# A change to a kernel

A Trainium2 kernel in Tile. Each change is traced through the code before it is run; then its result is given, and at the end why.

## The inputs

From the reference program:

~~~python
D_MODEL = 1024
BATCH = 1
SEQ = 128
DEPTH = 2
DEC_BATCH = 1
DEC_SEQ = 1024
PAST_LEN = 256
GRID_W = 64
RET_H = 4
RET_DK = 64
RET_DV = 64
RET_W = RET_H * RET_DV
DIFF_H = 4
DIFF_DH = 64
DIFF_DV = 2 * DIFF_DH
DIFF_W = DIFF_H * DIFF_DV
HG_H = 4
HG_DK = 64
HG_DV = 64
HG_W = HG_H * HG_DV
MIX_W = RET_W + DIFF_W + HG_W
SPLIT_SIZES = (RET_H * RET_DK, RET_H * RET_DK, RET_W, RET_W,
               DIFF_H * 2 * DIFF_DH, DIFF_H * 2 * DIFF_DH, DIFF_W, DIFF_W,
               HG_H * HG_DK, HG_H * HG_DK, HG_H * HG_DK, HG_W, HG_W)
IN_W = sum(SPLIT_SIZES)
RET_CHUNK = 64
HG_CHUNK = 32
QBLOCK = 128
ROPE_BASE = 10000.0
EPS = 1e-6
kernel_name = 'hybrid_diffusion_parallel_heads_step'
_drawn_inputs = setup_inputs
def setup_inputs(seed: int = 0) -> dict:
    key = jax.random.key(seed)
    ks = jax.random.split(key, 20)
    f32 = jnp.float32
    nrm = lambda k, shape: jax.random.normal(k, shape, f32)
    ret_base = jnp.log(2.0 ** (5.0 + jnp.arange(RET_H, dtype=f32)) - 1.0)
    return {
        'x_prompt': nrm(ks[0], (BATCH, SEQ, D_MODEL)),
        'x_sample': nrm(ks[1], (DEC_BATCH, DEC_SEQ, D_MODEL)),
        'c': nrm(ks[2], (DEC_BATCH, D_MODEL)),
        'c_ctx': nrm(ks[3], (D_MODEL,)),
        'cache_diff_k': nrm(ks[4], (DEC_BATCH, DEPTH, PAST_LEN, DIFF_H, 2, DIFF_DH)),
        'cache_diff_v': nrm(ks[5], (DEC_BATCH, DEPTH, PAST_LEN, DIFF_H, DIFF_DV)),
        'state_ret_fwd': 0.3 * nrm(ks[6], (DEC_BATCH, DEPTH, RET_H, RET_DK, RET_DV)),
        'state_ret_bwd': 0.3 * nrm(ks[7], (DEC_BATCH, DEPTH, RET_H, RET_DK, RET_DV)),
        'state_hgrn_fwd': 0.3 * nrm(ks[8], (DEC_BATCH, DEPTH, HG_H, HG_DK, HG_DV)),
        'state_hgrn_bwd': 0.3 * nrm(ks[9], (DEC_BATCH, DEPTH, HG_H, HG_DK, HG_DV)),
        'norm_g': 1.0 + 0.02 * nrm(ks[10], (DEPTH, D_MODEL)),
        'w_ada': 0.5 * D_MODEL ** -0.5 * nrm(ks[11], (DEPTH, D_MODEL, 3 * D_MODEL)),
        'b_ada': 0.02 * nrm(ks[12], (DEPTH, 3 * D_MODEL)),
        'w_in': D_MODEL ** -0.5 * nrm(ks[13], (DEPTH, D_MODEL, IN_W)),
        'w_out': MIX_W ** -0.5 * nrm(ks[14], (DEPTH, MIX_W, D_MODEL)),
        'ret_decay_logit': ret_base[None, None, :] + 0.1 * nrm(ks[15], (DEPTH, 2, RET_H)),
        'diff_qn_g': 1.0 + 0.02 * nrm(ks[16], (DEPTH, DIFF_DH)),
        'diff_kn_g': 1.0 + 0.02 * nrm(ks[17], (DEPTH, DIFF_DH)),
        'diff_lambda': 0.1 * nrm(ks[18], (DEPTH, 4, DIFF_DH)),
        'hgrn_lb_logit': 1.0 + 0.1 * nrm(ks[19], (DEPTH, HG_W)),
    }
def setup_inputs(seed=0):
    import zlib
    import numpy as np
    out = dict(_drawn_inputs(seed))
    spreads = {}
    factors = {'cache_diff_k': 3.21,
     'cache_diff_v': 2.875,
     'state_ret_fwd': 8.0,
     'state_ret_bwd': 8.0,
     'state_hgrn_fwd': 61.018,
     'state_hgrn_bwd': 56.8,
     'diff_qn_g': 23.644,
     'diff_kn_g': 7.919,
     'diff_lambda': 2.717}
    for name, (base, spread) in spreads.items():
        noise = np.random.default_rng([zlib.crc32(name.encode()), seed]).standard_normal(out[name].shape)
        drawn = base * np.exp(spread * noise) if base else spread * noise
        out[name] = jnp.asarray(drawn.astype(out[name].dtype))
    for name, factor in factors.items():
        out[name] = (out[name] * factor).astype(out[name].dtype)
    return out
~~~

## The kernel

This version passes the check below. Parts that the changes do not touch are left out, as marked.

~~~python
import heapq
import math
import re
from contextlib import ExitStack, contextmanager
import concourse.bacc as bacc
import concourse.bass as bass
import concourse.tile as tile
from concourse import mybir
from concourse._compat import with_exitstack
from concourse.masks import make_identity
F32 = mybir.dt.float32
F32R = mybir.dt.float32r
# ... lines 13 to 15 left out
AX = mybir.AxisListType
MUL, ADD, SUB, MIN, MAX = ALU.mult, ALU.add, ALU.subtract, ALU.min, ALU.max
P = 128
D = 1024
KT = D // P
NL = 8
NT = NL + 1
CTX = NL
DEPTH = 2
# ... lines 25 to 27 left out
NKEY = 1280
NKT = NT + 2
EB = 4
TW = NT * P
QTB = 2
# ... lines 33 to 39 stand in the diff
ACT_MOD = (3,)
XEARLY = 3
ACT_M = (1, 0)
DSTEP = 2
LOADS = ("x0 x1 x2 a0", "W x3 x4 x5 x6 x7 x8 a1")
RA = 3
AW = 256
ADO = 1
AD_TILES = {"rt1": (0, 4, 8), "gt0": (2, 6), "wo0": (0, 2, 4, 6, 8), "wo1": (1, 3, 5, 7)}
ZB = 3
LO_DVE = {"hv": 2, "hg": 2, "rt": 2, "gt": 2, "wo": 2}
GT = 3
NG = NT // GT
GW = GT * P
# ... lines 54 to 63 left out
):
    nc = tc.nc
    pool = lambda name, bufs, space=None: ctx.enter_context(
        tc.tile_pool(name=name, bufs=bufs, **({"space": space} if space else {})))
    const = pool("const", 1)
    lay = pool("lay", 1)
    htp = pool("ht", NG)
    wp = pool("wp", 5)
    rawp = pool("raw", 3)
    evp = pool("ev", 2)
    smp = pool("sm", 8)
    scope = {}
    psd = pool("psd", 2, bass.MemoryType.PSUM)
# ... lines 77 to 87 stand in the diff
    def buf(tag, width, bufs):
        return scope["pool"].tile([P, width], F32, tag=tag, name=tag, bufs=bufs)
    def r(ap):
        return ap.bitcast(F32R)
    def small(w, who):
        if "boot" in scope:
# ... lines 94 to 104 stand in the diff
        nc.scalar.copy(r(hi), src)
        (eng or nc.gpsimd).tensor_tensor(out=r(lo), in0=src, in1=hi, op=SUB)
    def rstd(ss, w, inv, who):
        v = small(w, who)
        nc.vector.tensor_scalar(out=v, in0=ss, scalar1=inv, scalar2=EPS, op0=MUL, op1=ADD)
        y = small(w, who)
        nc.scalar.activation(out=y, in_=v, func=AF.Ln)
        nc.scalar.activation(out=y, in_=y, func=AF.Exp, scale=-0.5)
        t = small(w, who)
        nc.vector.tensor_tensor(out=t, in0=y, in1=y, op=MUL)
        nc.vector.scalar_tensor_tensor(out=t, in0=t, scalar=-0.5, in1=v, op0=MUL, op1=MUL)
        o = small(w, who)
        nc.vector.scalar_tensor_tensor(out=o, in0=t, scalar=1.5, in1=y, op0=ADD, op1=MUL)
        return o
    def sigmoid(out, src, tmp=None):
        tmp = out if tmp is None else tmp
        nc.scalar.activation(out=tmp, in_=src, func=AF.Abs)
        nc.scalar.activation(out=tmp, in_=tmp, func=AF.Exp, scale=-1.0)
        nc.scalar.activation(out=tmp, in_=tmp, func=AF.Ln, bias=1.0)
        nc.vector.scalar_tensor_tensor(out=out, in0=src, scalar=0.0, in1=tmp, op0=MIN, op1=SUB)
        nc.scalar.activation(out=out, in_=out, func=AF.Exp)
    boot = scratch("boot")
    boot.__enter__()
    scope["boot"] = True
    nc.scalar.preload_act_table_set("natural_log_exp_and_others")
    ident = const.tile([P, P], F32, name="ident")
    make_identity(nc, ident)
    def as_columns(name, sources):
# ... lines 133 to 138 left out
        pt = psum_t()
        nc.tensor.transpose(pt[:, 0:n], rows[0:n, :], ident[0:n, 0:n])
        cols = const.tile([P, n], F32, name=name)
        nc.vector.tensor_copy(cols, pt[:, 0:n])
# ... lines 143 to 165 left out
        q = 32 * ((2 * kt + bank + kt // 2) % 4)
        nc.tensor.matmul(ps[q:q + 32, 0:w.shape[1]], lhsT=scd[:, kt], rhs=w, start=(kt < 4), stop=(kt >= 4),
                         tile_position=(0, q), skip_group_check=True)
    def ada_columns(l, j0, rows, n):
        if "boot" in scope:
            pt = scope["k"].tile([P, 512], F32, tag="k", name="pk")
        else:
            pt = psd.tile([P, 512], F32, tag="d", name="pd")
        for j in range(n // P):
            nc.tensor.matmul(pt[:, 2 * j:2 * j + 2], lhsT=rows[:, j * P:(j + 1) * P], rhs=sel, start=True, stop=True)
        if l not in mods:
            mods[l] = const.tile([P, 3 * KT, 2], F32, name=f"mod{l}")
        nc.vector.tensor_copy(mods[l][:, j0:j0 + n // P].rearrange("p a b -> p (a b)"), pt[:, 0:n // P * 2])
    def ada_finish(l, k=slice(0, KT)):
        mod, n = mods[l], k.stop - k.start
# ... lines 181 to 183 left out
        nc.vector.tensor_tensor(out=B, in0=mod[:, k], in1=bc(bcol[:, l, 0, k].unsqueeze(2), [P, n, 2]), op=ADD)
        nc.vector.tensor_tensor(out=A, in0=mod[:, k.start + KT:k.stop + KT],
# ... lines 186 to 188 left out
    def ada_load(lw, c0):
        w = buf("adw", KT * AW, scope["adw"]).rearrange("p (k n) -> p k n", k=KT)
        nc.sync.dma_start(w, w_ada[lw, :, c0:c0 + AW].rearrange("(k p) n -> p k n", p=P))
        return w
    def gate_finish(lw):
# ... lines 194 to 196 left out
        pt = psum_t()
        nc.tensor.transpose(pt[0:2 * KT, 0:P], g.rearrange("p k c -> p (k c)"), ident)
        rows = buf("osq", 512, 1)[0:2 * KT, 0:P]
        nc.scalar.copy(rows, pt[0:2 * KT, 0:P])
        gate_dram[lw] = dram.tile([KT * 2, P], F32, name=f"gd{lw}")
        nc.sync.dma_start(gate_dram[lw], rows)
    def ada_block(lw, c0, w):
        ps = psd.tile([P, 512], F32, tag="d", name="pd")
        for kt in range(KT):
            ada_matmul(ps, kt, 0, w[:, kt])
        rows = buf("osq", 512, 1)[:, 0:AW]
        nc.scalar.copy(rows, ps[:, 0:AW])
        ada_columns(lw, c0 // P, rows, AW)
        if c0 + AW == 2 * D:
            ada_finish(lw)
        elif c0 + AW == 3 * D:
            gate_finish(lw)
    def modulation(lw, starts, bufs):
        scope["adw"] = bufs
        starts, ahead = list(starts), []
        while starts or ahead:
            while starts and len(ahead) < bufs:
                ahead.append((starts[0], ada_load(lw, starts.pop(0))))
            yield
            ada_block(lw, *ahead.pop(0))
    def ada_half(half, raws):
        H = D // 2
        banks = [psum_s() for _ in range(2)]
        for kt in range(KT):
            for b, ps in enumerate(banks):
                ada_matmul(ps, kt, b, raws[kt][:, b * H:(b + 1) * H])
        for b, ps in enumerate(banks):
# ... lines 229 to 234 left out
    GATE_BLOCKS = [(0, 3), (3, 6), (6, 8)]
    OUT_BLOCKS = [(0, 384), (384, 768), (768, 1024)]
    def runs(starts):
        out = []
        for i, c0 in enumerate(starts):
            if out and out[-1][1] + out[-1][2] == c0:
                out[-1][2] += P
            else:
                out.append([i * P, c0, P])
        return out
    def block_source(l, blk):
        kind, i = blk
        if kind == "wo":
# ... lines 248 to 250 left out
        if kind == "gt":
            k0, k1 = GATE_BLOCKS[i]
            rs = runs(GATE_COLS[k0:k1])
            return (k1 - k0) * P, lambda kp: [(o, w[kp * 256:(kp + 1) * 256, c0:c0 + n]) for o, c0, n in rs]
        if kind == "hv":
            return 256, lambda kp: [(0, w[kp * 256:(kp + 1) * 256, 3840:4096])]
        base, step = {"hg": (3072, 256), "at": (1024, 512), "rt": (0, 256)}[kind]
        return 384, lambda kp: [(a * P, w[kp * 256:(kp + 1) * 256, base + a * step + i * P:base + a * step + (i + 1) * P])
                                for a in range(3)]
    def load_weights(l, blk):
        out = []
        n, source = block_source(l, blk)
        for kp in range(4):
            raw = rawp.tile([P, 2, WN], F32, tag="raw", name="raw")
# ... lines 265 to 268 left out
            eng = nc.vector if kp % 2 < LO_DVE.get(blk[0], 0) else nc.gpsimd
            eng.tensor_tensor(out=r(w[:, 1, :, 0:n]), in0=raw[:, :, 0:n], in1=w[:, 0, :, 0:n], op=SUB)
            out.append(w)
        return n, out
    def dense_t(ps, hTg, weights, a):
        n, ws = weights
        for kt in range(KT):
            w = ws[kt // 2]
            wh, wl = r(w[:, 0, kt % 2, a * P:(a + 1) * P]), r(w[:, 1, kt % 2, a * P:(a + 1) * P])
            xh, xl = r(hTg[:, kt, 0]), r(hTg[:, kt, 1])
            nc.tensor.matmul(ps, lhsT=wh, rhs=xh, start=(kt == 0), stop=False)
            nc.tensor.matmul(ps, lhsT=wh, rhs=xl, start=False, stop=False)
            nc.tensor.matmul(ps, lhsT=wl, rhs=xh, start=False, stop=(kt == KT - 1))
            if kt % DSTEP == DSTEP - 1 and kt < KT - 1:
                yield
    def dense(hT, weights, kts=range(KT)):
        n, ws = weights
        ps = psd.tile([P, 512], F32, tag="d", name="pd")
        for kt in kts:
            w = ws[kt // 2]
            wh, wl = r(w[:, 0, kt % 2, 0:n]), r(w[:, 1, kt % 2, 0:n])
            xh, xl = r(hT[:, kt, 0, :]), r(hT[:, kt, 1, :])
            nc.tensor.matmul(ps[:, 0:n], lhsT=xh, rhs=wh, start=(kt == kts[0]), stop=False)
            nc.tensor.matmul(ps[:, 0:n], lhsT=xh, rhs=wl, start=False, stop=False)
            nc.tensor.matmul(ps[:, 0:n], lhsT=xl, rhs=wh, start=False, stop=(kt == kts[-1]))
        return ps
    def token_slot(tiles, t):
        g, i = divmod(t, GT)
        if i == 0:
            tiles[g] = htp.tile([P, KT, 2, GW], F32, tag="hT", name="hT")
        return tiles[g][:, :, :, i * P:(i + 1) * P]
    def inverse_rms(x, who="h"):
        sq = buf("nsq", D, 1)
        ss = small(1, who)
        nc.scalar.activation(out=sq, in_=x, func=AF.Square, accum_out=ss)
# ... lines 304 to 308 left out
    def make_hT(l, t, x, hTs):
# ... lines 310 to 312 left out
        for hf in range(2):
            ps = psum_t()
# ... lines 315 to 317 left out
            for j in range(4):
                kt = 4 * hf + j
                Ak, Bk = A_col[l][:, kt, cond:cond + 1], B_col[l][:, kt, cond:cond + 1]
                if j < ACT_M[l]:
                    nc.scalar.activation(out=sq[:, kt * P:(kt + 1) * P], in_=ps[:, j * P:(j + 1) * P], func=AF.Identity,
                                         scale=Ak, bias=Bk)
# ... lines 324 to 348 left out
    def epilogue_attn(l, h, t, ps, gq, kd):
# ... lines 350 to 365 left out
        for m in range(2):
            nc.scalar.activation(out=zv[:, m], in_=src[:, m], func=AF.Copy, scale=rs[:, m:m + 1])
            nc.scalar.activation(out=kd4[:, m], in_=bc(src[:, 2 + m].unsqueeze(1), [P, 2, 64]), func=AF.Copy,
                                 scale=rs[:, 2 + m:3 + m])
# ... lines 370 to 387 left out
    def epilogue_hgrn_v(l, t, ps, part=None):
        z = evp.tile([P, 384], F32, tag="z", name="z", bufs=ZB)
        if part is None:
            nc.vector.tensor_copy(z[:, 0:256], ps[:, 0:256])
        else:
            nc.vector.tensor_tensor(out=z[:, 0:256], in0=ps[:, 0:256], in1=part, op=ADD)
        spill_out((l, "hv"), t, z[:, 0:256], 256)
    def epilogue_gate(l, i, t, ps):
        k0, k1 = GATE_BLOCKS[i]
        n = (k1 - k0) * P
        z = evp.tile([P, 384], F32, tag="z", name="z", bufs=ZB)
        sigmoid(z[:, 0:n], ps[:, 0:n])
        nc.vector.tensor_tensor(out=z[:, 0:n], in0=z[:, 0:n], in1=ps[:, 0:n], op=MUL)
        if i == 0:
            gates[t] = dram.tile([P, D], F32, name=f"gt{l}_{t}")
        nc.sync.dma_start(gates[t][:, k0 * P:k1 * P], z[:, 0:n])
    mixed, gates, mix = {}, {}, {}
    def mixed_out(l, t, kt, src):
        if l not in mixed:
            mixed[l] = dram.tile([NT, P, D], F32, name=f"mx{l}")
# ... lines 408 to 414 left out
    def make_mT(t, g, m, mTs):
        mT = token_slot(mTs, t)
        for hf in range(2):
            c = slice(hf * 512, (hf + 1) * 512)
            nc.gpsimd.tensor_tensor(out=g[:, c], in0=g[:, c], in1=m[:, c], op=MUL)
            pt = psum_t()
            for j in range(4):
                o = (4 * hf + j) * P
                nc.tensor.transpose(pt[:, j * P:(j + 1) * P], g[:, o:o + P], ident)
# ... lines 424 to 430 stand in the diff
                nc.tensor.transpose(pt[:, o:o + P], kd[:, (2 * a + m) * P:(2 * a + m + 1) * P], ident)
        dst, p2 = kst[:, :, j * P:(j + n) * P], pt[:, 0:2 * n * P].rearrange("p (m n) -> p m n", m=2)
        nc.scalar.copy(r(dst), p2)
        nc.vector.tensor_tensor(out=r(dst[64:128]), in0=p2[64:128], in1=dst[64:128], op=SUB)
    def attn_keys(l, h):
        kst = buf("kst", 2 * NKT * P, 2).rearrange("p (m n) -> p m n", m=2)
# ... lines 437 to 441 left out
        transposed_keys(kst, NT, 2, kd)
        return kst
    def attn_mixer(l, h, kst, nlam, lam_init):
# ... lines 445 to 455 left out
        def queries(i):
# ... lines 457 to 460 left out
            pt = psum_t()
            for m in range(2):
                nc.tensor.transpose(pt[:, m * P:(m + 1) * P], qd[:, m * P:(m + 1) * P], ident)
            qT = buf("qT", 512, QTB).rearrange("p (m a n) -> p m a n", m=2, a=2)
            hi_lo(qT[:, :, 0], qT[:, :, 1], pt[:, 0:256].rearrange("p (m n) -> p m n", m=2), nc.vector)
            return qT
        def scores(i, qT, r1):
            nk = NKEY if i < CTX else P
# ... lines 469 to 485 stand in the diff
            w2 = small(1, "s")
            nc.vector.scalar_tensor_tensor(out=w2, in0=r1[:, 1:2], scalar=s[:, 0:1], in1=nlam, op0=MUL, op1=MUL)
            nc.vector.scalar_tensor_tensor(out=e[0][:, 0:nk], in0=e[1][:, 0:nk], scalar=w2[:, 0:1],
                                           in1=e[0][:, 0:nk], op0=MUL, op1=ADD)
            return e[0]
        def values(tiles, us, r1):
            nq = len(tiles)
            W = nq * P
# ... lines 494 to 500 stand in the diff
                for a, j in enumerate(js):
                    for b, u in enumerate(us):
                        nc.tensor.transpose(pt[:, a * W + b * P:a * W + (b + 1) * P], u[:, j * P:(j + 1) * P], ident)
                m = len(js) * W
                wt = buf("wt", 1024, 2).rearrange("p (a n) -> p a n", a=2)
                nc.scalar.copy(r(wt[:, 0, 0:m]), pt[:, 0:m])
                nc.vector.tensor_tensor(out=r(wt[:, 1, 0:m]), in0=pt[:, 0:m], in1=wt[:, 0, 0:m], op=SUB)
                for a, j in enumerate(js):
                    Vh, Vl = (v[:, tks[j] * P:(tks[j] + 1) * P] for v in (vh, vl))
                    wh, wl = r(wt[:, 0, a * W:(a + 1) * W]), r(wt[:, 1, a * W:(a + 1) * W])
                    nc.tensor.matmul(po[:, 0:W], lhsT=r(Vh), rhs=wh, start=(j == 0), stop=False)
                    nc.tensor.matmul(po[:, 0:W], lhsT=r(Vh), rhs=wl, start=False, stop=False)
                    nc.tensor.matmul(po[:, 0:W], lhsT=r(Vl), rhs=wh, start=False, stop=(j == nj - 1))
            ou = buf("ou", 512, 1)
            oT = ou[:, 0:256]
            nc.scalar.copy(oT[:, 0:W], po[:, 0:W])
            pt = psum_t()
            for b in range(nq):
                nc.tensor.transpose(pt[:, b * P:(b + 1) * P], oT[:, b * P:(b + 1) * P], ident)
            ss = small(2, "v")
            for b in range(nq):
                nc.scalar.activation(out=oT[:, b * P:(b + 1) * P], in_=pt[:, b * P:(b + 1) * P], func=AF.Square, scale=r1[:, b, 0:1],
                                     accum_out=ss[:, b:b + 1])
            y = rstd(ss[:, 0:nq], nq, 1.0 / P, "v")
            nc.vector.scalar_tensor_tensor(out=y, in0=y, scalar=1.0 - lam_init, in1=r1[:, 0:nq, 0], op0=MUL, op1=MUL)
            md = ou[:, 256:512].rearrange("p (b n) -> p b n", b=2)
            nc.vector.tensor_tensor(out=md[:, 0:nq], in0=pt[:, 0:W].rearrange("p (b n) -> p b n", b=nq),
                                    in1=bc(y.unsqueeze(2), [P, nq, P]), op=MUL)
            mixed_out(l, tiles[0], 2 + h, md[:, 0:nq])
        order = (CTX, 0, 1, 2, 3, 4, 5, 6, 7)
        qTs = {t: queries(t) for t in order[0:2]}
        pending = None
        for tiles in ((CTX,), (0, 1), (2, 3), (4, 5), (6, 7)):
            r1 = small(4, "r").rearrange("p (b m) -> p b m", m=2)
            us = []
            for b, t in enumerate(tiles):
                us.append(scores(t, qTs.pop(t), r1[:, b]))
                ahead = order.index(t) + 2
                if ahead < NT:
                    qTs[order[ahead]] = queries(order[ahead])
# ... lines 541 to 550 stand in the diff
            pt = psum_s()
            for i in range(GT):
                nc.tensor.matmul(pt[:, i * P:(i + 1) * P], lhsT=K[pr, i * P:(i + 1) * P], rhs=qview(pr, i),
                                 start=True, stop=True)
            dst(hh, pt[:, 0:GW])
    def block_products(n, shift, kview, qview):
        pw = psum_w()
# ... lines 558 to 564 left out
    def state_updates(g, ktok, v):
        ps = psum_t()
# ... lines 567 to 573 left out
        U = buf("U", GW, 3).rearrange("p (d t n) -> p d t n", d=2, t=GT)
        nc.scalar.copy(U.rearrange("p d t n -> p (d t n)"), ps[:, 0:GW])
        return U
    def recurrence_outputs(l, p, kt, U, dec, QQ, A, v, init, outs):
        S = buf("S", 2 * NL * P, 1).rearrange("p (d t n) -> p d t n", d=2, t=NL)
        nc.gpsimd.memset(S, 0.0)
        for d in range(2):
            for hh in range(2):
                pr = slice(64 * hh, 64 * hh + 64)
                nc.sync.dma_start(S[pr, d, 0 if d == 0 else NL - 1, pr], init[d][0, l, 2 * p + hh])
# ... lines 584 to 636 left out
    def ret_tables(lg, lgc):
# ... lines 638 to 643 left out
        DT = tu[:, 0:512].rearrange("p (h n) -> p h n", h=4)
        qtab = tu[:, 512:1024].rearrange("p (a d n) -> p a d n", a=2, d=2)
        for h in range(4):
            nc.scalar.activation(out=ee[:, 0:P], in_=rel, func=AF.Exp, scale=lg[:, h:h + 1])
            nc.scalar.activation(out=ee[:, P:2 * P], in_=rel, func=AF.Exp, scale=lg[:, 4 + h:5 + h])
            nc.vector.scalar_tensor_tensor(out=ee[:, 0:P], in0=ee[:, 0:P], scalar=0.125, in1=up_, op0=MUL, op1=MUL)
            nc.vector.scalar_tensor_tensor(out=DT[:, h], in0=ee[:, P:2 * P], scalar=0.125, in1=lo_, op0=MUL, op1=MUL)
            nc.vector.tensor_tensor(out=DT[:, h], in0=DT[:, h], in1=ee[:, 0:P], op=ADD)
        for p in range(2):
            for d in range(2):
                nc.scalar.activation(out=qtab[:, p, d], in_=tpos[d], func=AF.Exp, scale=lgc[:, p, d:d + 1])
        return DT, qtab
    def ret_mixer(l, p, tab, DT, qtab):
        lg, lgc, kdec, sdec = tab
        v = load_v((l, "rt", p), 256)
        U, QQ, A = [], [], []
        for g in range(NG):
            pts = [psum_t() for _ in range(2)]
            kt_ = buf("rk", 2 * GW, 2).rearrange("p (d i n) -> p d i n", d=2, i=GT)
            for i in range(GT):
                z = buf("rz", 256, 3)
                nc.sync.dma_start(z, spill[(l, "rt", p, g * GT + i)][:, 0:256])
                for a in range(2):
                    nc.tensor.transpose(pts[a][:, i * P:(i + 1) * P], z[:, a * P:(a + 1) * P], ident)
                for d in range(2):
                    nc.gpsimd.tensor_tensor(
                        out=kt_[:, d, i].rearrange("p (a b) -> p a b", a=2),
                        in0=z[:, 128:256].rearrange("p (a b) -> p a b", a=2),
                        in1=bc(kdec[:, d, 2 * p:2 * p + 2].unsqueeze(2), [P, 2, 64]), op=MUL)
            qk = buf("rqk", 2 * GW, 2).rearrange("p (a n) -> p a n", a=2)
            for a in range(2):
                nc.scalar.copy(qk[:, a], pts[a][:, 0:GW])
            Qg = buf("QQ", 2 * GW, 4).rearrange("p (d n) -> p d n", d=2)
            for d in range(2):
                nc.gpsimd.tensor_tensor(out=Qg[:, 1 - d].rearrange("p (t n) -> p t n", n=P),
                                        in0=qk[:, 0].rearrange("p (t n) -> p t n", n=P),
                                        in1=bc(qtab[:, p, d].unsqueeze(1), [P, GT, P]), op=MUL)
            Ag = buf("A", 2 * GW, 4).rearrange("p (a n) -> p a n", a=2)
            def decayed(hh, pa):
                nc.vector.tensor_tensor(out=Ag[:, hh].rearrange("p (t n) -> p t n", n=P),
                                        in0=pa.rearrange("p (t n) -> p t n", n=P),
                                        in1=bc(DT[:, 2 * p + hh].unsqueeze(1), [P, GT, P]), op=MUL)
            products(decayed, qk[:, 1], lambda pr, i: qk[pr, 0, i * P:(i + 1) * P])
# ... lines 687 to 692 stand in the diff
        a = t[pr]
        return bass.AP(a.tensor, a.offset + off, [list(a.ap[0])] + dims)
    def hgrn_gates(l, p, g, weights):
        F = buf("F", 2 * GW, 2).rearrange("p (d n) -> p d n", d=2)
        q = buf("q", GW, 1)
        for a in (1, 2, 0):
            ps = psd.tile([P, 512], F32, tag="d", name="pd")[:, 0:GW]
            yield from dense_t(ps, hT[g], weights, a)
            with tc.high_priority(HP):
                if a:
                    sigmoid(F[:, a - 1], ps)
                else:
                    nc.scalar.mul(q, ps, 0.125)
            yield
        if l > 0:
            nc.vector.tensor_scalar(out=F, in0=F, scalar1=oml[:, p:p + 1], scalar2=lb[:, p:p + 1], op0=MUL, op1=ADD)
        KK = buf("KK", 2 * GW, 3).rearrange("p (d n) -> p d n", d=2)
        QQ = buf("QQ", 2 * GW, 4).rearrange("p (d n) -> p d n", d=2)
# ... lines 711 to 713 left out
        Kd = buf("Kc", GW, 3)
        nc.gpsimd.tensor_tensor(out=Kd, in0=KK[:, 0], in1=KK[:, 1], op=ADD)
        A = buf("A", 2 * GW, 4).rearrange("p (a n) -> p a n", a=2)
        C = buf("C", 6 * 32, 2).rearrange("p (a i n) -> p a i n", a=2, n=32)
        nc.scalar.copy(C, block_products(32, 0, lambda pr, o, b: Kd[pr, o:o + 32], lambda pr, o, b: q[pr, o:o + 32]))
        yield F, KK, QQ, A, C
    def hgrn_levels(l, p, g, F, KK, QQ, A, C):
        tot = F
        A4 = A.rearrange("p a (i n) -> p a i n", n=P)
        for level in range(7):
            h = 1 << level
            n = GW // (2 * h)
            if h < 32:
                Kc = buf("Kc", GW, 3)
                nc.scalar.copy(Kc.rearrange("p (n two h) -> p n two h", two=2, h=h),
                               strided(KK, 0, [[2 * h, n], [GW + h, 2], [1, h]]))
                pw = block_products(32, 0, lambda pr, o, b: Kc[pr, o:o + 32],
                                    lambda pr, o, b: strided(QQ, o, [[2 * h, 16 // h], [GW + h, 2], [1, h]], pr))
# ... lines 732 to 748 left out
            yield tot
    def hgrn_update(g, KK, v):
        ktok = []
        for d in range(2):
            pt = psum_t()
            for i in range(GT):
                nc.tensor.transpose(pt[:, i * P:(i + 1) * P], KK[:, d, i * P:(i + 1) * P], ident)
            k = buf("ktok", GW, 2)
            nc.scalar.copy(k, pt[:, 0:GW])
            ktok.append(k)
        return state_updates(g, lambda d, i, hh: ktok[d][:, i * P + 64 * hh:i * P + 64 * hh + 64], v)
    def hgrn_unit(l, p, g, pair):
        if g == 0:
            pair["w"] = nxt.pop()
        for i, got in enumerate(hgrn_gates(l, p, g, pair["w"])):
            if i == 0 and g == 0:
                prefetch(l, 1 + p)
            if got is None:
                yield
        F, KK, QQ, A, C = got
        for tot in hgrn_levels(l, p, g, F, KK, QQ, A, C):
            yield
        if g == 0:
            pair["v"] = load_v((l, "hv"), p * P)
        pair["U"].append(hgrn_update(g, KK, pair["v"]))
        pair["tot"].append(tot)
        pair["QQ"].append(QQ)
        pair["A"].append(A)
        yield
# ... lines 778 to 781 left out
    def staggered(units, gap):
        waiting, active, rounds = list(units), [], 0
        while waiting or active:
            if waiting and rounds % gap == 0:
                active.append(waiting.pop(0))
            for u in list(active):
# ... lines 788 to 793 stand in the diff
    def layer_tables(l):
        kexp = lay.tile([P, 2], F32, name="kexp")
        nc.sync.dma_start(kexp, ret_tab[:, 640:642])
        x = lay.tile([P, 8], F32, name="lgx")
# ... lines 798 to 800 left out
        nc.scalar.activation(out=e, in_=e, func=AF.Exp, scale=-1.0)
        nc.scalar.activation(out=e, in_=e, func=AF.Ln, bias=1.0)
        lg = lay.tile([P, 8], F32, name="lg")
        nc.vector.scalar_tensor_tensor(out=lg, in0=x, scalar=0.0, in1=e, op0=MIN, op1=SUB)
# ... lines 805 to 811 left out
        nc.scalar.activation(out=kdec, in_=kdec, func=AF.Exp)
        nc.vector.tensor_scalar(out=kdec, in0=kdec, scalar1=0.125, scalar2=None, op0=MUL)
        sdec = lay.tile([P, 2, 2], F32, name="sdec")
        nc.scalar.activation(out=sdec, in_=lgc, func=AF.Exp, scale=128.0)
        gq = lay.tile([P, 2, 64], F32, name="gq")
# ... lines 817 to 819 left out
        lam_init = 0.8 - 0.6 * math.exp(-0.3 * l)
        lp = evp.tile([P, 384], F32, tag="z", name="lp", bufs=ZB)[:, 0:256]
# ... lines 822 to 826 left out
        nc.vector.tensor_reduce(out=s2, in_=pr, axis=AX.X, op=ADD)
        nc.scalar.activation(out=s2, in_=s2, func=AF.Exp)
        nlam = lay.tile([P, 1], F32, name="nlam")
        nc.vector.scalar_tensor_tensor(out=nlam, in0=s2[:, 1:2], scalar=-lam_init, in1=s2[:, 0:1], op0=ADD, op1=SUB)
        return (lg, lgc, kdec, sdec), gq, nlam, lam_init
    x1 = {}
    def x_source(l, t):
        if l == 0:
            return x_prompt[0] if t == CTX else x_sample[0, t * P:(t + 1) * P]
# ... lines 836 to 842 stand in the diff
        elif l + 1 < DEPTH:
            nxt.append(load_weights(l + 1, blocks[l + 1][0]))
    nxt, hT, xs = [], {}, {}
    first, slots, parts, raws = {}, {}, {}, {0: [], 1: []}
    def load(what):
        if what == "W":
            prefetch(0, -1)
        elif what[0] == "x":
# ... lines 851 to 853 left out
        else:
            half = int(what[1])
            for kt in range(KT):
# ... lines 857 to 860 left out
                raws[half].append(raw)
    def transposed_half(t, hf):
        ps = psum_t()
# ... lines 864 to 868 left out
        ps = transposed_half(t, hf)
# ... lines 870 to 872 left out
    def modulated_half(t, hf):
        cond = 1 if t == CTX else 0
        src = first.pop((t, hf), None)
        dst = src
        if src is None:
            src, dst = transposed_half(t, hf), buf("xm", 512, 2)
        for j in range(4):
            kt = 4 * hf + j
            c, Ak, Bk = slice(j * P, (j + 1) * P), A_col[0][:, kt, cond:cond + 1], B_col[0][:, kt, cond:cond + 1]
            if j in ACT_MOD:
                nc.scalar.activation(out=dst[:, c], in_=src[:, c], func=AF.Identity, scale=Ak, bias=Bk)
# ... lines 884 to 900 left out
    for t in range(NT):
        slots[t] = token_slot(hT, t)
# ... lines 903 to 910 left out
        if t == 0:
            weights = nxt.pop()
        ps = dense(slots[t], weights, range(4))
        parts[t] = buf("part", 256, NT)
# ... lines 915 to 919 left out
        ps = dense(slots[t], weights, range(4, KT))
# ... lines 921 to 931 left out
    nc.vector.tensor_tensor(out=lbm, in0=lbl[:, 0], in1=lbl[:, 1], op=MAX)
    lbe = const.tile([P, 2, 2], F32, name="lbe")
    nc.vector.tensor_tensor(out=lbe, in0=lbl, in1=bc(lbm.unsqueeze(1), [P, 2, 2]), op=SUB)
    nc.scalar.activation(out=lbe, in_=lbe, func=AF.Exp)
# ... lines 936 to 943 left out
    nc.vector.tensor_scalar(out=oml, in0=lb, scalar1=-1.0, scalar2=1.0, op0=MUL, op1=ADD)
    boot.__exit__(None, None, None)
    scope.clear()
    def token_dense(t, weights):
# ... lines 948 to 953 stand in the diff
            c0, c1 = OUT_BLOCKS[i]
            gv = buf("gv", 2 * WN, 2)[:, 0:2 * n].rearrange("p (c n) -> p c n", c=2)
            gd = gate_dram[l].rearrange("(k c) n -> c k n", c=2)[:, c0 // P:c1 // P]
            for cond in range(2):
                nc.sync.dma_start(gv[:, cond].rearrange("p (k n) -> p k n", n=P),
# ... lines 959 to 964 stand in the diff
                if t + MB < NT:
                    mix[t + MB] = load_mixed(l, t + MB)
            ps = token_dense(t, weights)
            if kind == "at" and t % 2 == 0:
                kd = buf("kd", 512, 2)
                late.append((t, min(2, NT - t), kd))
            if kind != "wo":
                with tc.high_priority(HP):
                    if kind == "hv":
                        epilogue_hgrn_v(l, t, ps)
                    elif kind == "at":
                        epilogue_attn(l, i, t, ps, gq, kd[:, t % 2 * 256:t % 2 * 256 + 256])
                    elif kind == "rt":
# ... lines 978 to 980 left out
            else:
# ... lines 982 to 985 left out
                y = evp.tile([P, 384], F32, tag="z", name="yo", bufs=ZB)
                nc.vector.tensor_tensor(out=y[:, 0:n], in0=ps[:, 0:n], in1=gv[:, cond], op=MUL)
                nc.vector.tensor_tensor(out=dst, in0=dst, in1=y[:, 0:n], op=ADD)
                if l + 1 < DEPTH:
                    if i == 0:
                        xh[t] = dram.tile([P, D], F32, name=f"x{l}_{t}")
                    nc.sync.dma_start(xh[t][:, c0:c1], dst)
                    if i == 2:
                        nc.sync.dma_start(xt[:, 0:c0], xh[t][:, 0:c0])
# ... lines 995 to 999 left out
            if t == 0:
                prefetch(l, bi)
            if (kind, i) == ("gt", 2) and t == MIX_AT:
                mix.update({u: load_mixed(l, u) for u in range(MB)})
            if mod and t in AD_TILES.get(f"{kind}{i}", ()):
# ... lines 1005 to 1030 stand in the diff
            DT, qtab = ret_tables(tab[0], tab[1])
            gate_mod = modulation(l, range(2 * D, 3 * D, AW), 1)
            run(1)
            for _ in gate_mod:
                pass
        keys, xh, hT_next = {}, {}, {}
        with scratch("attn"):
            run(2)
        with scratch("out"):
            following = modulation(l + 1, range(0, 2 * D, AW), ADO) if l + 1 < DEPTH else None
            run(3)
        x1, hT = xh, hT_next
# ... lines 1043 to 1049 left out
class Node:
    def __init__(self, i, place, psum):
        text = i.concise(deps=True)
        self.name, self.engine, self.prio = i.name, ENGINES[str(i.engine).split(".")[-1]], (i.bass_priority or 0, place)
# ... lines 1054 to 1056 left out
        self.dma, self.tile, self.after, self.shared = i.opcode == "DMACopy", None, {}, False
        self.touches = set(re.findall(r"@(\w+)_set", text))
        parts = text[text.find("out=["):].split("] in=[")
        (out, src) = [[(t, [int(n) for _, n in re.findall(r"\[(-?\d+), (\d+)\]", a)])
                       for t, a in re.findall(r"@(\w+)_set[^:\]]*:(\[\[.*?\]\])", x)]
# ... lines 1062 to 1064 left out
        from_psum = any(t in psum for t, _ in src)
        columns = sum(math.prod(s[1:]) == 1 < n for _, s in src)
        wide = len(src) - columns > 1
        if not self.engine:
            self.holds = self.lasts = 0
        elif self.dma:
# ... lines 1071 to 1098 left out
def dependencies(instructions, tags, psum):
    raw, nodes, users = {}, {}, {}
    for place, i in enumerate(instructions):
        raw[i.name] = i, [[d for d in m[1].split(",") if d] if m else [] for m in
                          (re.search(rf"(?<![a-z_]){kind}=\[([^\]]*)\]", i.concise(deps=True)) for kind in ("deps", "no_sync_deps"))]
# ... lines 1104 to 1117 left out
        for kind, ds in zip((RESULT, IN_ORDER), raw[name][1]):
# ... lines 1119 to 1141 left out
        self.nodes, self.users, self.tags, self.bufs = nodes, users, tags, bufs
# ... lines 1143 to 1187 left out
def list_schedule(nodes, prio, back=False, buffers=None):
    held = {n: max(x.holds, x.lasts if back and x.dma and x.engine == "SP" else 0) for n, x in nodes.items()}
# ... lines 1190 to 1203 left out
    later, ready, order = ({e: [] for e in free} for _ in range(3))
    began, late, known, tile, moved, port = {}, {}, dict.fromkeys(nodes, 0.0), None, 0.0, 0.0
    def put(n):
# ... lines 1207 to 1209 left out
        elif not buffers or buffers.take(n):
            for t in buffers.opens[n] if buffers else ():
                for d in buffers.users[buffers.taken[t]] if buffers.taken[t] else ():
                    wait = lag(nodes[d], nodes[n], RELEASE)
                    known[n] = max(known[n], began[d] + wait + late[d] * (wait > 0))
            heapq.heappush(later[nodes[n].engine], (known[n], prio[n], n))
    def follow(n):
        for s, wait in then[n]:
            known[s] = max(known[s], began[n] + wait + late[n] * (wait > 0))
# ... lines 1219 to 1221 left out
        if buffers:
            for s in buffers.used(n):
                put(s)
    for n in sorted([n for n in nodes if not needs[n]], key=prio.get):
        put(n)
    while any(later.values()) or any(ready.values()):
        at, e = min((free[e] if ready[e] else max(free[e], later[e][0][0]), e) for e in free if ready[e] or later[e])
        while later[e] and later[e][0][0] <= at:
            heapq.heappush(ready[e], heapq.heappop(later[e])[1:])
        passed = []
        while port > at and nodes[ready[e][0][1]].shared and len(ready[e]) > 1 and len(passed) < PASS:
            passed.append(heapq.heappop(ready[e]))
        if passed and nodes[ready[e][0][1]].shared:
            heapq.heappush(ready[e], passed.pop(0))
# ... lines 1236 to 1239 left out
        if x.shared:
            at = max(at, port)
            port = at + x.lasts
        if e == "PE":
            at += SWITCH * (tile not in (None, x.tile))
            tile = x.tile
        began[n], free[e] = at, at + held[n]
# ... lines 1247 to 1249 left out
        order[e].append(n)
        follow(n)
    assert len(began) == len(nodes), (len(began), len(nodes))
    if buffers:
        buffers.tie()
    if back:
        began = {n: -began[n] - held[n] for n in nodes}
    return order, began
def scheduled(nodes, users, tags, bufs):
    order, began = list_schedule(nodes, {n: x.prio for n, x in nodes.items()})
    buffers = Buffers(nodes, users, tags, bufs)
    for _ in range(ROUNDS):
        _, latest = list_schedule(nodes, {n: -b for n, b in began.items()}, back=True)
        order, began = list_schedule(nodes, latest, buffers=buffers)
    return order, began
def allocations(nodes, users, began, tags):
    takers = {}
    for t, ns in users.items():
        takers.setdefault(tags[t], []).append((min((began[n], n) for n in ns), t))
    pairs = set()
    for of_tag in takers.values():
        last = None
        for (_, taker), t in sorted(of_tag):
            for n in users[t]:
                if not nodes[n].after.keys() & users[t]:
# ... lines 1275 to 1278 left out
def backbone_kernel(tc, *args):
    draft = bacc.Bacc("TRN2", target_bir_lowering=False, num_devices=1)
    with tile.TileContext(draft) as first:
        trace(first, *[draft.dram_tensor(a.tensor.name, a.tensor.shape, a.tensor.dtype,
                                         kind="ExternalInput" if k < len(args) - len(_OUTS) else "ExternalOutput").ap()
                       for k, a in enumerate(args)])
        names = [i.name for i in draft.cur_bb.bb.instructions]
    (drafted,) = first.compile_state.ordered_instructions_by_block.values()
    place = {n: k for k, n in enumerate(names)}
    tags = {t.name: t.tag for t in first.info.tiles}
    psum = {t.name for t in first.info.tiles if t._space == bass.MemoryType.PSUM}
    nodes, users = dependencies(sorted(drafted, key=lambda i: place.get(i.name, -1)), tags, psum)
    order, began = scheduled(nodes, users, tags, {t.name: t.tag_meta.bufs for t in first.info.tiles})
    pairs = [p for e in order for p in zip(order[e], order[e][1:])]
    pairs += sorted(allocations(nodes, users, began, tags))
# ... lines 1294 to 1296 left out
    for before, after in pairs:
        tc.add_manual_dep(mine[after], before, mybir.DependencyInfo(mybir.DependencyClass.NoSync,
                                                                    mybir.DependencyReason.DATA), reason="order")
# ... lines 1300 to 1302 left out
_OUTS = [((1, 128, 1024), 'float32'), ((1, 1024, 1024), 'float32'), ((1, 2, 128, 4, 2, 64), 'float32'),
         ((1, 2, 128, 4, 128), 'float32'), ((1, 2, 4, 64, 64), 'float32'), ((1, 2, 4, 64, 64), 'float32'),
         ((1, 2, 4, 64, 64), 'float32'), ((1, 2, 4, 64, 64), 'float32')]
def _constants():
# ... lines 1307 to 1310 left out
    tab = np.zeros((1024, 2, 64), f32)
# ... lines 1312 to 1318 left out
    ret = np.zeros((128, 642), f32)
# ... lines 1320 to 1332 left out
def kernel(**inputs):
# ... lines 1334 to 1342 left out
    for name, a in feed.items():
        arrays[f"in_{name}_dram"] = a
        args.append(nc.dram_tensor(f"in_{name}_dram", a.shape, _mybir.dt.from_np(a.dtype), kind="ExternalInput").ap())
    for i, (shape, dtype) in enumerate(_OUTS):
        dt = _mybir.dt.from_np(_np.dtype(dtype))
        args.append(nc.dram_tensor(f"out_{i}_dram", shape, dt, kind="ExternalOutput").ap())
# ... lines 1349 to 1352 left out
~~~

## The check

Each version is built for the chip and then run in the instruction-level simulator with its race detector on. The run must end, and the outputs must be finite and agree with the reference within bounds. A version can fail by a data race, a semaphore race, a deadlock, NaN or inf, wrong values, a read of memory that it has not written, or a refusal by the build. The simulator fills memory that was never written with NaN and refuses most reads of bytes that still belong to an earlier tile. Tile gives a tile its slot at its first write; tiles of one tag take their slots in the order in which the code first writes them, while other ready work may be reordered; a deadlock over slots is found when the kernel is built.

## Change 1, to the kernel above

~~~diff
--- before.py
+++ after.py
@@ -33,7 +33,7 @@
 HG_GAP = 8
 KLATE = 2
 XB = 8
-PLAN = ("rt0", "rt1 Mr0 gt0 Mr1", "at0 Ma0 at1 Ma1 at2 Ma2 at3 Ma3 gt1", "gt2 wo0 wo1 wo2")
+PLAN = ("rt0", "rt1 Mr0+gt0 Mr1", "at0 Ma0+at1 Ma1+at2 Ma2+at3 Ma3+gt1", "gt2 wo0 wo1 wo2")
 MIX_Q = 2
 MB = 2
 MIX_AT = 6
@@ -77,11 +77,11 @@
     pst = pool("pst", 2, bass.MemoryType.PSUM)
     dram = pool("dram", 1, bass.MemoryType.DRAM)
     @contextmanager
-    def scratch(name, wide=False):
+    def scratch(name):
         with ExitStack() as st:
-            scope["wide"] = wide
+            scope["wide"] = name == "hgrn"
             scope["pool"] = st.enter_context(tc.tile_pool(name=name, bufs=1, reuse_waits="tile"))
-            for tag, bufs in (("w", 2),) if wide else (("s", 3), ("k", 1)):
+            for tag, bufs in {"hgrn": {"w": 2}, "attn": {"S": 1, "x": 1}}.get(name, {"s": 3, "k": 1}).items():
                 scope[tag] = st.enter_context(tc.tile_pool(name=name + tag, bufs=bufs, space=bass.MemoryType.PSUM,
                                                            reuse_waits="tile"))
             yield
@@ -94,11 +94,16 @@
             return buf(f"{who}{w}", w, 8)
         return smp.tile([P, w], F32, tag=f"{who}{w}", name=f"{who}{w}")
     def psum_t():
+        scope["n"] = (scope.get("n", 0) + 1) % 3
+        if "x" in scope and not scope["n"] and scope.get("on"):
+            return scope["x"].tile([P, 512], F32, tag="x", name="px")
         return pst.tile([P, 512], F32, tag="t", name="pt")
     def psum_s():
         return psum_w()[:, 0] if scope["wide"] else scope["s"].tile([P, 512], F32, tag="s", name="ps_s")
     def psum_w():
         return scope["w"].tile([P, 2, 512], F32, tag="w", name="ps_w")
+    def psum_k():
+        return psum_t()
     def bc(ap, shape):
         return ap.broadcast_to(shape)
     def hi_lo(hi, lo, src, eng=None):
@@ -424,7 +429,7 @@
             hi_lo(mT[:, 4 * hf:4 * hf + 4, 0], mT[:, 4 * hf:4 * hf + 4, 1],
                   pt.rearrange("p (k n) -> p k n", n=P), nc.vector)
     def transposed_keys(kst, j, n, kd):
-        pt = scope["k"].tile([P, 512], F32, tag="k", name="pk")
+        pt = psum_k()
         for a in range(n):
             for m in range(2):
                 o = (m * n + a) * P
@@ -469,17 +474,16 @@
             e, s = [], small(2, "s")
             chunks = ((0, 0, 512), (512, 512, 512), (1024, NT * P, 256)) if i < CTX else ((0, CTX * P, P),)
             for m in range(2):
-                mx = small(4, "s")
+                mx = small(1, "s")
                 em = buf("e", NKEY, EB)
-                for x, (o, k0, n) in enumerate(chunks):
-                    S = psum_s()
+                S = scope["S"].tile([P, 3 * 512], F32, tag="S", name="ps_S")
+                for o, k0, n in chunks:
                     for a in range(2):
-                        nc.tensor.matmul(S[:, 0:n], lhsT=r(qT[:, m, a]), rhs=r(kst[:, m, k0:k0 + n]),
+                        nc.tensor.matmul(S[:, o:o + n], lhsT=r(qT[:, m, a]), rhs=r(kst[:, m, k0:k0 + n]),
                                          start=(a == 0), stop=(a == 1))
-                    nc.vector.tensor_scalar(out=em[:, o:o + n], in0=S[:, 0:n], scalar1=1.0, scalar2=None,
-                                            op0=MUL, op1=MAX, accum_out=mx[:, x:x + 1])
-                nc.vector.tensor_reduce(out=mx[:, 3:4], in_=mx[:, 0:len(chunks)], axis=AX.X, op=MAX, negate=True)
-                nc.scalar.activation(out=em[:, 0:nk], in_=em[:, 0:nk], func=AF.Exp, bias=mx[:, 3:4],
+                nc.vector.tensor_scalar(out=em[:, 0:nk], in0=S[:, 0:nk], scalar1=-1.0, scalar2=None,
+                                        op0=MUL, op1=MIN, accum_out=mx)
+                nc.scalar.activation(out=em[:, 0:nk], in_=em[:, 0:nk], func=AF.Exp, scale=-1.0, bias=mx[:, 0:1],
                                      accum_out=s[:, m:m + 1])
                 e.append(em)
             nc.vector.reciprocal(out=r1, in_=s)
@@ -494,7 +498,7 @@
             latent = tiles[0] < CTX
             tks = [j for j in range(NKT) if j != CTX] if latent else [CTX]
             nj = len(tks)
-            po = psum_s()
+            po = psum_k()
             for j0 in range(0, nj, 2):
                 js = list(range(j0, min(nj, j0 + 2)))
                 pt = psum_t()
@@ -541,10 +545,12 @@
                 if pending and b == 0:
                     values(*pending)
                     pending = None
+                yield
             if pending:
                 values(*pending)
             pending = (tiles, us, r1)
         values(*pending)
+        yield
     def products(dst, K, qview):
         for hh in range(2):
             pr = slice(64 * hh, 64 * hh + 64)
@@ -687,6 +693,7 @@
             U.append(state_updates(g, lambda d, i, hh: kt_[:, d, i, 64 * hh:64 * hh + 64], v))
             QQ.append(Qg)
             A.append(Ag)
+            yield
         recurrence_outputs(l, p, 6 + p, U, lambda d, t: sdec[:, p, d:d + 1], QQ, A, v,
                            (state_ret_fwd, state_ret_bwd), (new_ret_f, new_ret_b))
     def strided(t, off, dims, pr=slice(0, P)):
@@ -788,6 +795,11 @@
                 if next(u, "done") == "done":
                     active.remove(u)
             rounds += 1
+    def woven(strands):
+        while any(strands):
+            for strand in strands:
+                while strand and next(strand[0], "done") == "done":
+                    strand.pop(0)
     def hgrn_mixers(l):
         pairs = [{"U": [], "tot": [], "QQ": [], "A": []} for _ in range(2)]
         staggered([hgrn_unit(l, p, g, pairs[p]) for p in range(2) for g in range(NG)], HG_GAP)
@@ -836,7 +848,7 @@
         return x1[t]
     blocks = {}
     for l in range(DEPTH):
-        blocks[l] = [("hv", 0), ("hg", 0), ("hg", 1)] + [(x[:2], int(x[2:])) for p in PLAN for x in p.split() if x[0] != "M"]
+        blocks[l] = [("hv", 0), ("hg", 0), ("hg", 1)] + [(x[:2], int(x[2:])) for p in PLAN for x in re.split("[ ,+]", p) if x[0] != "M"]
     def prefetch(l, bi):
         if bi + 1 < len(blocks[l]):
             nxt.append(load_weights(l, blocks[l][bi + 1]))
@@ -948,6 +960,8 @@
         return dense(hT[t // GT][:, :, :, t % GT * P:(t % GT + 1) * P], weights)
     def project(l, bi, xh=None, mod=None):
         kind, i = blocks[l][bi]
+        if (kind, i) in (("at", 1), ("gt", 2)):
+            scope["on"] = kind == "at"
         weights = nxt.pop()
         n = weights[0]
         if kind == "wo":
@@ -959,6 +973,7 @@
                                   gd[cond].unsqueeze(0).broadcast_to([P, n // P, P]))
         if kind == "at":
             kst, late = attn_keys(l, i), []
+            keys[i] = kst
         for t in range(NT):
             if (kind, i) == ("wo", 0):
                 make_mT(t, *mix.pop(t), hT)
@@ -1005,26 +1020,24 @@
                 next(mod, None)
             while kind == "at" and late and t >= min(CTX, late[0][0] + 1 + KLATE):
                 transposed_keys(kst, *late.pop(0))
-        if kind == "at":
-            return kst
+            yield
     for l in range(DEPTH):
         tab, gq, nlam, lam_init = layer_tables(l)
+        def work(part, x):
+            i = int(x[-1])
+            if x[:2] == "Mr":
+                return ret_mixer(l, i, tab, DT, qtab)
+            if x[0] == "M":
+                return attn_mixer(l, i, keys.pop(i), nlam, lam_init)
+            bi = blocks[l].index((x[:2], i))
+            return project(l, bi, xh if x[0] == "w" else None,
+                           gate_mod if part == 1 else following if x in ("wo0", "wo1") else None)
         def run(part):
             for x in PLAN[part].split():
-                i = int(x[-1])
-                if x[:2] == "Mr":
-                    ret_mixer(l, i, tab, DT, qtab)
-                elif x[0] == "M":
-                    attn_mixer(l, i, keys.pop(i), nlam, lam_init)
-                else:
-                    bi = blocks[l].index((x[:2], i))
-                    mod = gate_mod if part == 1 else following if x in ("wo0", "wo1") else None
-                    k = project(l, bi, xh if x[0] == "w" else None, mod)
-                    if k is not None:
-                        keys[i] = k
-        with scratch("hgrn", wide=True):
+                woven([[work(part, y) for y in z.split(",")] for z in x.split("+")])
+        with scratch("hgrn"):
             if l > 0:
-                project(l, 0)
+                woven([[project(l, 0)]])
             hgrn_mixers(l)
             run(0)
         with scratch("ret"):
~~~

### Trace

**Step 1. The hunks, in order.**
- PLAN: `+` now joins items that share one `woven` call: Mr0 with gt0, Ma0 with at1, Ma1 with at2, Ma2 with at3, Ma3 with gt1.
- `scratch`: PSUM pools are now chosen by name. "hgrn" gets w x2, "attn" gets S x1 and x x1, and all others get s x3 and k x1.
- `psum_t`: a counter modulo 3. Every third call takes tag `x` when `scope["on"]` is true.
- `psum_k`: new, returns `psum_t()`.
- `transposed_keys`: takes `psum_k()` in place of tag `k`.
- `scores`: one S tile of 1536 columns, one negated copy with a MIN accumulator, then Exp with scale -1.
- `values`: `po` comes from `psum_k()`, formerly `psum_s()`.
- `attn_mixer`, `ret_mixer` and `project` become generators. `woven` is added.
- `blocks`: PLAN is split by regex.
- `project`: sets `scope["on"]` at at1 and gt2, and stores `keys[i]` itself.
- `work` and `run`: build the strands.

**Step 2. PSUM banks.** `psd` 2 and `pst` 2 make 4 banks. In "attn", S is 3 x 512 x 4 = 6144 bytes, or 3 banks, and x is 1, so the total is 8. "hgrn" has 4 + 2 x 2 = 8. The others have 4 + 3 + 1 = 8. All fit the 8 banks per partition.

**Step 3. Is a missing or stale pool used?** `scope["s"]` is stale in "attn". The former users there were `scores` and `values`, and both have moved off `psum_s`. `products` runs in "ret", where `s` exists. `scope["x"]` stays as a key after "attn" closes. The first item of "out" is gt2, and the first statement in its generator after unpacking sets `scope["on"] = kind == "at"`, which is False. `modulation` is lazy and has not started by then. In layer 1, `on` stays False until at1. The stale key is therefore never used.

**Step 4. Names and generator order.** `re.split("[ ,+]", p)` on "at0 Ma0+at1 ..." yields the blocks in trace order, so each `nxt.pop()` gets its own weights. `work` calls `keys.pop(0)` when Ma0's strand is built. at0's `woven` call has finished by then, and `keys[i] = kst` ran inside it. `following` is evaluated only when part is not 1 and the block is a wo, the item being a conditional expression, and at that time it is defined. `xh` is read only for wo. Every name has a writer before its first read.

**Step 5. The scores arithmetic.** For a latent tile the outputs are S[0:512], S[512:1024] and S[1024:1280]. Each matmul lies within one 2 KiB bank, so each `start` clears only its own bank. `em` = -S, and `mx` = min(-S) = -max(S). The activation gives exp(S - max), the former value. For CTX, o = 0 and n = 128 = nk. VectorE may read PSUM, with one PSUM tensor input here. The Trainium skill's PSUM page requires a matmul output to stay within one bank, and it does; its advanced-details page lets one instruction read several banks. No unwritten S column is read. S has one slot: map m = 1 waits for the copy of m = 0, which depends on nothing later.

**Step 6. What does `po` share now?** `po` lives from its first matmul at j = 0 to `nc.scalar.copy(oT[:, 0:W], po[:, 0:W])`, after the matmul at j = 9. In between, latent tiles have nj = 10 and j0 = 0, 2, 4, 6, 8, so there are five `pt = psum_t()` calls. Number `po`'s call k. The transposes take calls k+1 to k+5, and the final transposed result takes k+6. `values` has no yield, so no call of another strand falls between.

If k is not 0 modulo 3, `po` is in tag `t`. Its `t` partners reuse the other free slot, and the call in `x` is read out by the ScalarE copy and the VectorE subtraction. That drains. If k is 0 modulo 3, `po` is in `x`, and so is call k+3, the transposes at j0 = 4. Tag `x` has one slot. Does k reach 0 modulo 3 while `on` is true?

**Step 7. Counting calls in Ma0+at1.** Let c be the count before at0. at0 makes 1 call in `attn_keys` and 5 for `late`, 6 in all, which is 0 modulo 3. Count on from there:
- Round 1: Ma0 makes two opening queries and one more (3). at1 sets `on` True and loads keys (4).
- Round 2: query (5), `values(CTX)` with `po` at 6, three calls, to 8. It has nj = 1 and only call 7 inside, so it is safe.
- Round 3: query (9).
- Round 4: query (10), `values` of tiles 0 and 1 with `po` at 11, seven calls, to 17. at1 at t = 3 makes 1 (18).
- Round 5: query (19).
- Round 6: query (20), `po` at 21, to 27. at1 at t = 5 makes 1 (28).
- Round 7: query (29).
- Round 8: `po` at 30, to 36. at1 at t = 7 makes 1 (37).
- Round 9: at1 at t = 8 flushes two (39).
- Round 10: `po` at 40, to 46.

**Step 8. Dependence on c.** c may include calls in left-out lines, such as any in `recurrence_outputs`, so it cannot be formed from the print. The four latent `po` calls are c+11, c+21, c+30 and c+40, with residues c+2, c, c and c+1. All three residues occur, so one of them is 0 whatever c is. The left-out body of `epilogue_attn` could shift this count if it took such a tile. Even so, there are 16 latent `values` calls per layer over four mixers, nearly all issued with `on` true.

**Step 9. Following that call.** `po` takes `x` at its first matmul, j = 0. The pt of j0 = 4 is first written later in the same tag and needs the only `x` slot. The slot is released after `po`'s last accessor, the copy to `oT`. That copy needs the matmuls of j = 4 to 9, which read `wt`, filled from that same pt. The ring is pt waits for `po`'s release, the copy waits for the matmuls, and the matmuls wait for pt. Scheduling cannot break it, because both tiles have one tag with one slot. Previously `po` was in `s`, with pts in `t`.

**Step 10. Remaining places.** `transposed_keys` uses its tile briefly. `ret_mixer`'s two pts per group run in "ret" with `on` False, so they fit `t`'s two slots. gt0 woven with Mr0 uses `psd` for its dense products, and one brief `t` tile in `gate_finish`.

**Step 11. Weighing.** Names, banks and score arithmetic hold. The circular wait on the single `x` slot follows from the printed call sequence for any starting residue. The forecast is a deadlock over slots, found when the kernel is built, before any value is compared.

Verdict before the run: it deadlocks (chance of passing: 4 in 100).

### Result

The version deadlocked.

~~~text
DeadlockException: Deadlock detected!
Tile gq_12775 (needed by I-12776, InstDMACopy from kernel.py::829) is waiting for a slot of tag 'gq' (without tag= or offset=, a tile's tag is its name) of pool 'lay' (bufs=1); all of that tag's slots are held by gq_993.
Tile w_6042 (needed by I-6043, InstTensorCopy from kernel.py::273) is waiting for a slot of tag 'w' (without tag= or offset=, a tile's tag is its name) of pool 'wp' (bufs=5); all of that tag's slots are held by w_5406, w_5413, w_5420, w_5427, w_6035.
Tile raw_7330 (needed by I-7331, InstDMACopy from kernel.py::271) is waiting for a slot of tag 'raw' (without tag= or offset=, a tile's tag is its name) of pool 'raw' (bufs=3); all of that tag's slots are held by raw_6038, raw_6045, raw_6052.
Tile qd_6767 (needed by I-6768, InstDMACopy from kernel.py::465) is waiting for a slot of tag 'qd' (without tag= or offset=, a tile's tag is its name) of pool 'attn' (bufs=2); all of that tag's slots are held by qd_6486, qd_6578.
Tile vhl_7196 (needed by I-7200, InstTensorCopy from kernel.py::110) is waiting for a slot of tag 'vhl' (without tag= or offset=, a tile's tag is its name) of pool 'attn' (bufs=2); all of that tag's slots are held by vhl_5897, vhl_5898.
Tile px_6335 (needed by I-6336, InstMatmult from kernel.py::507) is waiting for a slot of tag 'x' of pool 'attnx' (bufs=1); all of that tag's slots are held by px_6306.
Tile pt_6452 (needed by I-6453, InstMatmult from kernel.py::436) is waiting for a slot of tag 't' of pool 'pst' (bufs=2); all of that tag's slots are held by pt_6349, pt_6363.
Tile ps_S_6554 (needed by I-6555, InstMatmult from kernel.py::482) is waiting for a slot of tag 'S' of pool 'attnS' (bufs=1); all of that tag's slots are held by ps_S_6473.
Tile e_6472 (needed by I-6480, InstTensorScalarPtr from kernel.py::484) is waiting for a slot of tag 'e' (without tag= or offset=, a tile's tag is its name) of pool 'attn' (bufs=4); all of that tag's slots are held by e_6062, e_6180, e_6272, e_6461.
[cut]
~~~

## Trying a fix

Step 9 found it: `px_6335`, the transposes' tile, waits for the one `x` slot, held by `px_6306`, which is `po`; `pt_6349` and `pt_6363` hold `t`. `po = psum_k()` is at fault. A repair must keep `po` out of `x`; `t` has two slots.

~~~diff
--- before.py
+++ after.py
@@ -499,5 +499,5 @@
             tks = [j for j in range(NKT) if j != CTX] if latent else [CTX]
             nj = len(tks)
-            po = psum_k()
+            po = pst.tile([P, 512], F32, tag="t", name="pt")
             for j0 in range(0, nj, 2):
                 js = list(range(j0, min(nj, j0 + 2)))
~~~

With `po` always in `t`, the transposes have the other `t` slot and, every third call, `x`. Each such tile is emptied by the copy and subtraction into `wt`, neither of which waits for the end of `po`. `values` never yields, so no second long-lived tile enters `t`. The bank total stays 8. The risks are a left-out tile of tag `t` held longer, or a fault in the MIN accumulator or the weaving that the deadlock hid. Chance of passing: 85 in 100.

The patched version passed the check.

The run confirms that `po` in the single `x` slot was the fault and that the patched version's values agree with the reference; it was not run on a chip. The patch cures the fault and keeps the change. It gives up the turn of `po` in the rotation: transposes in `values` have one `t` slot, plus `x` while `on` is true. The printed code shows no other such place. Keeping `po` out of `x` was not the only repair, as the try had it: keeping the transposes of `values` out of `x` while `po` holds it would also break the ring.

## Why change 1 failed

The rule is that a tile held until later work is done must not share a one-slot tag with a tile that is first written after it and that this work needs. It follows from the code: `po` is open across every pass of `values` that calls `psum_t()`. The kernel before kept them apart, with `po = psum_s()` in `s`, which had three slots, and the transposes in `pst`.

On a chip. The build stops while the instructions are being ordered, so no program exists and nothing reaches a chip.

The trace in hindsight. Steps 6 to 9 decided it, and the passing run bears out step 6, that `po` in tag `t` drains. Two details are false, and neither changes the forecast. Step 8 drops the six calls of at0: with c taken before at0, as step 7 defines it, `po` falls at c+17, c+27, c+36 and c+46. The residues are still c+2, c, c and c+1, so the argument stands. Step 9 says that the matmuls of j = 4 to 9 read `wt` filled from the blocked pt; only those of j = 4 and 5 do, which is enough to close the ring. Step 8 could not form c, and the left-out body of `epilogue_attn` could have shifted the count, so step 11 claims too much in saying that the wait follows from the printed call sequence; the deadlock settled that a collision occurs but did not number the call. The patched version keeps the stale pool key, the regex split and the three-bank scores tile of steps 3 to 5, and its pass supports what those steps concluded.

To carry over. When a change rotates PSUM tiles among pools by a call counter, list for each long-lived accumulator which later calls, made before its last reader, fall into the same tag. Compare that with the tag's slots for every starting residue of the counter.
